# A change to a kernel

A Trainium2 kernel in raw Bass. Each change is traced through the code before it is run; then its result is given, and at the end why.

## The inputs

From the reference program:

~~~python
D_MODEL = 1024
BATCH = 1
SEQ = 512
DEPTH = 2
CTX_LEN = 256
GRID_W = 64
N_EVEN = (DEPTH + 1) // 2
N_ODD = DEPTH // 2
EPS = 1e-6
D_FOURIER = D_MODEL // 2
N_FOURIER_GROUPS = 4
FOURIER_GROUP_DIM = D_FOURIER // N_FOURIER_GROUPS
D_HYENA = D_MODEL // 2
HYENA_EMB_DIM = 33
HYENA_BANDS = (HYENA_EMB_DIM - 1) // 2
HYENA_FILTER_WIDTH = 64
HYENA_TARGET = 1e-2
HYENA_FAST_DECAY_PCT = 0.3
HYENA_SLOW_DECAY_PCT = 1.5
HYENA_MIN_DECAY = math.log(HYENA_TARGET) / HYENA_FAST_DECAY_PCT
HYENA_MAX_DECAY = math.log(HYENA_TARGET) / HYENA_SLOW_DECAY_PCT
MLA_HEADS = 16
Q_LORA_RANK = 256
KV_LORA_RANK = 128
QK_NOPE_DIM = 64
QK_ROPE_DIM = 32
V_HEAD_DIM = 64
QK_HEAD_DIM = QK_NOPE_DIM + QK_ROPE_DIM
ROPE_THETA = 10000.0
Q_BLOCK = 128
D_FF = 2816
N_MEM = 256
DA_HEADS = 4
DA_HEAD_DIM = 64
DA_V_DIM = 2 * DA_HEAD_DIM
DA_WIDTH = DA_HEADS * DA_V_DIM
HG_HEADS = 4
HG_DK = 128
HG_DV = 128
HG_WIDTH = HG_HEADS * HG_DV
HG_CHUNK = 64
HG_MIN_FORGET = 1e-20
MX_HEADS = 4
CONV_W = 3
def setup_inputs(seed=0):
    out = dict(first_inputs(seed))
    for name, value in second_inputs(seed + 1).items():
        if name != "x":
            out[name + "_2"] = value
    return out
def setup_inputs(seed=0):
    import zlib
    import numpy as np
    out = dict(_drawn_inputs(seed))
    spreads = {}
    factors = {'ctx': 3.252,
     'norm1': 7.996,
     'norm2': 33.733,
     'b_mod': 3.244,
     'ffn_conv_b': 64.0,
     'hy_conv_b': 8.0,
     'hy_filt_b1': 8.0,
     'hy_filt_b2': 8.0,
     'hy_filt_b3': 8.0,
     'hy_freq': 8.0,
     'mla_q_a_norm': 63.108,
     'mla_kv_a_norm': 64.0,
     'mla_q_norm': 58.258,
     'mla_k_norm': 64.0,
     'da_lambda_2': 3.129,
     'da_norm_g_2': 33.149,
     'hg_lb_fwd_2': 8.0,
     'hg_lb_bwd_2': 8.0,
     'hg_norm_g_2': 29.293,
     'conv_b_2': 6.651,
     'mem_2': 4.727,
     'w_mem_kv_2': 4.661}
    for name, (base, spread) in spreads.items():
        noise = np.random.default_rng([zlib.crc32(name.encode()), seed]).standard_normal(out[name].shape)
        drawn = base * np.exp(spread * noise) if base else spread * noise
        out[name] = __import__('jax').numpy.asarray(drawn.astype(out[name].dtype))
    for name, factor in factors.items():
        out[name] = (out[name] * factor).astype(out[name].dtype)
    return out
~~~

## The kernel

This version passes the check below. Parts that the changes do not touch are left out, as marked.

~~~python
import math
from contextlib import ExitStack
from functools import partial
from itertools import chain, count
import numpy as np
import concourse.bass as bass
from concourse import mybir
ALU = mybir.AluOpType
ACT = mybir.ActivationFunctionType
AX = mybir.AxisListType.X
F32 = mybir.dt.float32
F32R = mybir.dt.float32r
# ... lines 13 to 15 left out
S = 512
SC = 256
DFF = 2816
FT = DFF // 128
EPS = 1e-6
# ... lines 21 to 31 stand in the diff
               ("ffn_conv_b", 44), ("hy_conv_w", 36), ("hy_conv_b", 12), ("hy_bias", 4),
               ("mla_q_a_norm", 2), ("mla_kv_a_norm", 1), ("ln_in_g_2", 8), ("ln_in_b_2", 8),
               ("hg_lb_fwd_2", 8), ("hg_lb_bwd_2", 8), ("ln1_g_2", 16), ("ln1_b_2", 16),
               ("conv_w_2", 264), ("conv_b_2", 88), ("ln2_g_2", 16), ("ln2_b_2", 16),
               ("filt", 4)]:
    PCOLS[_n] = _at
    _at += _w
NP = _at
ROWS = {"mla_q_norm": 0, "mla_k_norm": 96, "da_norm_g_2": 192, "hg_norm_g_2": 448, "da_lambda_2": 704}
NROW = 1216
class Steps:
# ... lines 43 to 45 left out
    def up(self, *key):
        self.n += 1
        if key:
            assert Steps.counted or key not in self.value, key
            self.value[key] = self.n
        return self.sem, 1
    def at(self, *key):
        if not Steps.counted:
            return self.sem, self.value.get(key, 0)
        return self.sem, self.value[key]
    def now(self):
        return self.sem, self.n
# ... lines 58 to 68 left out
class Banks:
# ... lines 70 to 73 left out
        self.turn, self.holder, self.kept = list(range(8)), [None] * 8, set()
        self.place, self.former, self.pools = {}, {}, {}
    def claim(self, pool, n):
        self.pools[pool] = [x for x in self.turn if x not in self.kept][:n]
        self.kept.update(self.pools[pool])
    def take_in(self, pool, *key):
        b = self.pools[pool].pop(0)
        self.pools[pool].append(b)
        self.former[key], self.holder[b], self.place[key] = self.holder[b], key, b
        return b
    def release(self, pool):
        for b in self.pools.pop(pool):
            self.kept.discard(b)
            self.turn.remove(b)
            self.turn.append(b)
    def take(self, *key):
        b = next(x for x in self.turn if x not in self.kept)
        self.turn.remove(b)
        self.turn.append(b)
        self.former[key], self.holder[b] = self.holder[b], key
        self.place[key] = b
        return b
# ... lines 96 to 103 left out
    def emptied(self, key, steps, *name):
        up = steps.up(*name)
        self.empty[key] = (steps.sem, steps.n)
        return up
    def free(self, *key):
        before = self.former[key]
        if before is None:
            return None, 0
        return self.empty[before] if Steps.counted else (None, 0)
# ... lines 113 to 117 left out
class Engine:
    def __init__(self, e):
        self.e, self.met = e, {}
    def wait_ge(self, sem, value):
        if value > self.met.get(id(sem), 0):
            self.met[id(sem)] = value
            self.e.wait_ge(sem, value)
# ... lines 125 to 139 left out
        self.copy, self.activation, self.mul = e.copy, e.activation, e.mul
# ... lines 141 to 143 left out
        self.tensor_tensor, self.tensor_copy, self.memset = e.tensor_tensor, e.tensor_copy, e.memset
class Ring:
# ... lines 146 to 151 stand in the diff
    def raw(self, src, n, parts=128):
        if self.n == len(self.order):
            self.order.append((src, parts, n))
        self.n += 1
        return self.n - 1
# ... lines 157 to 163 stand in the diff
        self.ask(self.p + SPLITS)
        return self.p - 1
    def here(self, name):
        at = self.beside.setdefault(self.n, [])
        if name not in at:
            at.append(name)
    def ap(self, r):
        src, parts, n = self.order[r]
        return self.tile[0:parts, r % SLOTS, 0:n]
    def landed(self, r):
        return self.sems[r % SLOTS], 16 * (r // SLOTS + 1)
    def frees(self, r, steps, *name):
        up = steps.up(*name)
        self.freed[r] = (steps.sem, steps.n)
        return up
    def frees_too(self, r, steps):
        self.freed[r] = (steps.sem, steps.n)
class Parts:
    def __init__(self, high, low):
        self.high, self.low = high, low
# ... lines 184 to 187 left out
        self.key, self.units = key, units
        self.last, self.kt = units[-1][0], units[-1][2]
class Linear:
    def __init__(self, ring, name):
        self.ring, self.name, self.groups = ring, name, []
    def group(self, key, srcs):
        units = []
        for src, n, k0, k1 in srcs:
# ... lines 196 to 199 left out
    def rows(self, src, n0, n1, kt, per=8, k0=0, kind="n"):
        for n in range(n0, n1):
            self.group((kind, n) if kind != "n" else n,
                       [(src[n][:, (k0 + a) * 128:(k0 + min(a + per, kt)) * 128], (min(a + per, kt) - a) * 128,
                         a, min(a + per, kt)) for a in range(0, kt, per)])
        return self
    def crossed(self, src, n, kt, per):
        units = [[] for _ in range(n)]
# ... lines 208 to 214 left out
    for _ in gen:
        pass
def program(nc, dr, out):
    ctx = ExitStack()
    with ctx:
# ... lines 220 to 223 left out
        X = sb("X", [128, 8, S])
        CX = sb("CX", [128, 8, SC])
        ringt = sb("ring", [128, SLOTS, SLOT])
        pv = sb("pv", [128, NP])
        rows = sb("rows", [128, NROW])
# ... lines 229 to 236 left out
        T = sb("T", [128, NT, 512])
        WH = sb("WH", [128, SPLITS, SLOT], F32R)
        WL = sb("WL", [128, SPLITS, SLOT], F32R)
        base = (nc.sbuf_base + 31) // 32 * 32
        slab = sb("slab", [128, ARENA + 8])
        AR = nc.alloc_sbuf_tensor_at("AR", [128, ARENA], F32, offset=base)
# ... lines 243 to 258 stand in the diff
        def ps(*key):
            return PS[bank.place[key]]
        def col(name, i, parts=128):
            return pv[0:parts, PCOLS[name] + i:PCOLS[name] + i + 1]
# ... lines 263 to 273 left out
        def hx(k):
# ... lines 275 to 280 left out
            return [(dr[name][lead][c][q], 1024, 2 * q, 2 * q + 2) for q in range(4)]
        def ffn_plan(name, wname, dname, i, nst):
# ... lines 283 to 289 stand in the diff
                if p + 1 < len(sizes):
# ... lines 291 to 296 stand in the diff
        L_out = Linear(ring, "fh_out").rows(dr["fh_w_out"], 0, 8, 8)
        L_ffn0 = ffn_plan("ffn0", "ffn_w_up", "ffn_w_down", 0, 2)
        L_a = Linear(ring, "mla_a").rows(dr["mla_w_a"], 0, 3, 8)
        L_o = Linear(ring, "mla_o").rows(dr["mla_w_o"], 0, 8, 8)
        L_ffn1 = ffn_plan("ffn1", "ffn_w_up", "ffn_w_down", 1, 1)
        L_tok, L_mq, L_hg, L_hv, L_mix, L_ffb = [], [], [], [], [], []
        for l_ in range(2):
# ... lines 304 to 308 left out
            L_hg.append(Linear(ring, f"hg{l_}").rows(dr["w_in_feat"][l_], 0, 12, 8))
            t_ = Linear(ring, f"hv{l_}")
            for c_ in (3, 4):
# ... lines 312 to 336 stand in the diff
                ring.rest += 1
# ... lines 338 to 347 stand in the diff
            opened = []
            for g in pair:
                streams = ins(g)
# ... lines 351 to 353 left out
            for k in range(pair[0].kt):
                c = slice(k * 128, k * 128 + 128)
                for g, streams, bs, p in opened:
                    if k == 0:
                        pe.wait_ge(*low_done(p))
                    for i, (get, N, ready) in enumerate(streams):
# ... lines 360 to 362 left out
                        pe.wait_ge(*ready.high(k))
                        pe.matmul(o, WH[:, p % SPLITS, c], get(k)[0], k == 0, False)
                        pe.matmul(o, WL[:, p % SPLITS, c], get(k)[0], False, False)
                for g, streams, bs, p in opened:
                    for i, (get, N, ready) in enumerate(streams):
                        pe.wait_ge(*ready.low(k))
                        m = pe.matmul(PS[bs[i]][:, 0:N], WH[:, p % SPLITS, c], get(k)[1], False, k == g.kt - 1)
                    if k == g.kt - 1:
                        m.then_inc(*split.pe.up("used", p))
                yield
        def unit_pe(pe, L, g, unit, streams, bs, order=None):
            p, k0, k1 = unit
# ... lines 375 to 377 left out
            for k in order:
                c = slice((k - k0) * 128, (k - k0) * 128 + 128)
                high, low = WH[:, p % SPLITS, c], WL[:, p % SPLITS, c]
                first, last = k0 == 0 and k == order[0], k1 == g.kt and k == order[-1]
                for i, (get, N, ready) in enumerate(streams):
                    o = PS[bs[i]][:, 0:N]
                    xh, xl = get(k)
# ... lines 385 to 411 left out
        def linear_pe(pe, L, ins, beside=None, groups=None, front=0):
# ... lines 413 to 520 left out
        COLUMNS = {"in": [(c, j) for c in (4, 5, 6) for j in range(4)],
# ... lines 522 to 633 left out
                pool.tensor_copy(T[:, acc, 0:N], src).then_inc(*nm.g.up("add", name, k))
            else:
                pool.wait_ge(*nm.g.at("add", name, k - 1))
                pool.tensor_tensor(T[:, acc, 0:N], T[:, acc, 0:N], src, ALU.add).then_inc(*nm.g.up("add", name, k))
# ... lines 638 to 642 left out
        def whole_pe(pe, name, N, at, shared=None):
# ... lines 644 to 653 left out
            dve.tensor_scalar(T[:, r, 0:N], ps("sum", name)[:, 0:N], 1.0 / DD, eps, ALU.mult,
                              ALU.add).then_inc(*bank.emptied(("sum", name), nm.v, "ms", name))
# ... lines 656 to 681 left out
            def low(j):
                k, s = items[j]
                if in_pool(sts, k, s, inplace):
                    return
                hi, lo = sts[s].parts(k)
                dve.wait_ge(*nm.a.at("high", name, j))
                dve.scalar_tensor_tensor(lo, part_d(sts, j, k, s, inplace), sts[s].bias(k), hi, ALU.add,
                                         ALU.subtract).then_inc(*nm.v.up("low", name, j))
# ... lines 690 to 698 left out
                root = ps("whole", q.name)[:, 0:q.N] if q.r is None else T[:, q.r, 0:q.N]
# ... lines 700 to 750 left out
        def ln_sums_a(act, q, n, done):
            if n == 0:
                act.activation(spare[:, :], ones[:, 0:1], ACT.Sqrt).then_inc(*nm.a.up())
            act.wait_ge(*done)
            if n >= 2:
                act.wait_ge(*nm.g.at("add", q.name + "2", n - 2))
            act.activation(T[:, 4 + n % 2, :], X[:, n, :], ACT.Square).then_inc(*nm.a.up("square", q.name, n))
        def ln_sums_g(pool, q, n, done):
            if n < 7:
                gather_g(pool, q.name, n, 6, X[:, n, :], S, done)
                gather_g(pool, q.name + "2", n, 7, T[:, 4 + n % 2, :], S, nm.a.at("square", q.name, n))
# ... lines 762 to 786 left out
            dve.scalar_tensor_tensor(t, ps("sum", q.name)[:, 0:128], 1.0 / D, T[:, 2, 0:128], ALU.mult,
                                     ALU.subtract).then_inc(*bank.emptied(("sum", q.name), nm.v))
# ... lines 789 to 794 left out
        def mean_a(act, q):
            act.wait_ge(*nm.pe.at("first total", q.name))
            act.activation(T[:, 2, 0:128], ps("first", q.name)[:, 0:128], ACT.Square, scale=1.0 / D).then_inc(
                *bank.emptied(("first", q.name), nm.a, "square of mean", q.name))
            root_a(act, q.name, 128, 0)
            act.wait_ge(*nm.pe.at("mean", q.name))
            act.mul(T[:, 1, :], ps("mean", q.name)[:, :], 1.0 / D).then_inc(*nm.a.up("mean", q.name))
        def ln_g(pool, q):
            for k in range(OFF, 8):
                pool.wait_ge(*nm.a.at("mean", q.name))
                pool.tensor_tensor(X[:, k, :], X[:, k, :], T[:, 1, :], ALU.subtract).then_inc(*nm.g.up("off", q.name, k))
# ... lines 806 to 841 left out
        def conv_a(act, steps, name, dst, src, w1, b):
            act.activation(dst, src, ACT.Identity, scale=w1, bias=b).then_inc(*steps.up("conv", *name))
# ... lines 844 to 953 left out
        ORDER = ((0, 0), (0, 1), (1, 0))
# ... lines 955 to 1106 left out
            dve.reciprocal(sm[:, 192:200], ps("sizes")[:, 0:8]).then_inc(*bank.emptied(("sizes",), hy.v, "rn"))
# ... lines 1108 to 1342 left out
        def out_v(dve):
            for k in range(4, 8):
                for s in range(2):
                    hi, lo = halves[s](k)
                    dve.wait_ge(*trn.a.at("y", k, s))
                    dve.tensor_tensor(lo, y_of(k, s), hi, ALU.subtract).then_inc(*trn.v.up("low", k, s))
            for g in L_out.groups:
                residual_v(dve, L_out, g, g.key, 2, 0, 2)
        def out_g(pool):
            for s in (1, 0):
                for k in range(4):
                    hi, lo = halves[s](k)
                    pool.wait_ge(*trn.a.at("y", k, s))
                    pool.tensor_tensor(lo, y_of(k, s), hi, ALU.subtract).then_inc(*trn.g.up("low", k, s))
            for g in L_out.groups:
                rest_to(pool, g.last + 2)
                residual_g(pool, g.key, ["n1x", "n1c"])
            rest_to(pool, g.last + 3)
# ... lines 1361 to 1367 stand in the diff
        def gate_tile(L, n, s, val_conv):
            N = (S, SC)[s]
            return T[:, (2 * n + s) % 4 if L.nst == 2 else n % 2 if val_conv else n % 4, 0:N]
        def ffn_pe(pe, L, ready, beside=None):
            def ins(g):
                if g.key[0] == "up":
                    return [(halves[s], (S, SC)[s], ready(s)) for s in range(L.nst)]
                o = L.bounds[g.key[0]]
                return [(lambda k, s=s: hidden(L, o + k, s), (S, SC)[s],
                         lambda k, s=s: [fw.v.at("low", L.name, o + k, s)]) for s in range(L.nst)]
            linear_pe(pe, L, ins, beside, front=2)
        def ffn_a(act, L, cw, cb, val_conv, down_a, end=lambda: None, beside=iter(())):
            slots = 8 if L.nst == 2 else 12
            for x, g in enumerate(L.groups):
# ... lines 1382 to 1384 left out
                kind, nn = g.key
# ... lines 1386 to 1388 left out
                n, val = nn // 2, nn % 2
# ... lines 1390 to 1413 left out
        def ffn_v(dve, L, cw, val_conv, down_v, beside=iter(())):
# ... lines 1415 to 1433 left out
                        dve.tensor_tensor(d, d, d2, ALU.mult).then_inc(*fw.v.up("gated", L.name, n, s))
# ... lines 1435 to 1445 left out
        def ffn_g(pool, L, down_g, end=lambda: None):
# ... lines 1447 to 1452 left out
        def is_final(L, g):
            return g.key[0] == len(L.sizes) - 1
        def ffn1_v(dve, L, beside=iter(())):
            def down(dve, L, g):
                residual_v(dve, L, g, g.key[1], 5, L.i, L.nst)
            ffn_v(dve, L, lambda j, n: col("ffn_conv_w", 66 * L.i + 22 * j + n), False, down, beside)
        def ffn1_a(act, L, sums, beside=iter(())):
            def down(act, L, g):
                if is_final(L, g):
                    residual_a(act, L, g, g.key[1], sums)
# ... lines 1463 to 1465 left out
            def down(pool, L, g):
                if is_final(L, g):
                    residual_g(pool, g.key[1], sums)
            ffn_g(pool, L, down)
        def last_ffn_a(act, L, q, cw, cb, val_conv, beside=iter(())):
            def down(act, L, g):
                if is_final(L, g):
                    ln_sums_a(act, q, g.key[1], lin.v.at("res", L.name, g.key, 0))
            ffn_a(act, L, cw, cb, val_conv, down, lambda: mean_a(act, q), beside)
        def last_ffn_g(pool, L, q):
            def down(pool, L, g):
                if is_final(L, g):
                    ln_sums_g(pool, q, g.key[1], lin.v.at("res", L.name, g.key, 0))
            ffn_g(pool, L, down, lambda: ln_g(pool, q))
# ... lines 1480 to 1502 left out
            def ready(s):
                return parts_done("n2", sts, s)
# ... lines 1505 to 1902 left out
        def latent(heads, last_mod, front, turn, back, values, high, banks=lambda: None, end=lambda i: None):
# ... lines 1904 to 1984 left out
            def high(k):
                if k:
                    lat_low_v(dve, k - 1)
# ... lines 1988 to 1992 left out
            def high(k):
                if k < 6:
                    lat_high_a(act, k)
# ... lines 1996 to 2114 left out
        def ln_a(act, q, between=lambda: None, casts=0):
# ... lines 2116 to 2375 left out
        TOTS = {1: 4096, 2: 8192, 4: 4096, 8: 5632, 16: 6400, 32: 26624, 64: 26816, 128: 26912}
# ... lines 2377 to 2729 left out
        def mix_pe(pe, l):
            L, streams = L_mix[l], [(mixed, S, lambda k: [trn.v.at("mix", l, k)])]
# ... lines 2732 to 2755 left out
        def mix_g(pool, l, q):
            rest_to(pool, L_mix[l].groups[0].units[0][0] + 2)
            for g in L_mix[l].groups:
                rest_to(pool, g.last + 2)
# ... lines 2760 to 2772 stand in the diff
        ins_of = [ln_in, ln_2[0]]
        def tensor(pe):
            pe.wait_ge(*lds["ident"])
            pe.wait_ge(*st0.g.at("ones"))
# ... lines 2777 to 2801 left out
            for l in range(2):
                ready = parts_done(ins_of[l].name, [ins_of[l]], 0, True)
# ... lines 2804 to 2820 left out
                ln_pe(pe, ln_1[l], lin.v.at("res", L_mix[l].name, 7, 0))
                if l == 0:
                    mem_keys_pe(pe, 1, lambda: whole_pe(pe, ln_1[0].name, S, 0))
# ... lines 2824 to 2836 stand in the diff
            dve.wait_ge(*lds["masks"])
            dve.tensor_copy(masks[:, :], buf(20480, 640).bitcast(I32)).then_inc(*st0.v.up("masks"))
# ... lines 2839 to 2941 left out
        def gpsimd(pool):
            pool.memset(cs[:, :, :], 0.0).then_inc(*st0.g.up("zero"))
            pool.memset(ones[:, :], 1.0).then_inc(*st0.g.up("ones"))
# ... lines 2945 to 2958 left out
            for l in range(2):
# ... lines 2960 to 2962 left out
                rest_to(pool, g.last + 3)
                recur_in_g(pool, l)
# ... lines 2965 to 2971 stand in the diff
            sp.dma_start(X[:, :, :], dr["xT"]).then_inc(*lds["x"])
            sp.dma_start(CX[:, :, :], dr["ctxT"]).then_inc(*lds["cx"])
            sp.dma_start(buf(20480, 640).bitcast(I32), dr["masks"]).then_inc(*lds["masks"])
            for r in range(len(ring.order) + 1):
                for name in ring.beside.get(r, ()):
                    if name == "inputs":
                        sp.dma_start(rows[:, :], dr["rows"]).then_inc(*lds["rows"])
# ... lines 2979 to 2981 left out
                        sp.dma_start(wf[0:64, :], dr["filt_w"]).then_inc(*lds["fw"])
                        sp.dma_start(tabs, dr["rope1f"].rearrange("p (a b) -> p a b", a=4)).then_inc(*lds["rope"])
                    elif name == "cond in":
                        sp.wait_ge(*nm.a.at("high", "n0", 15))
                        sp.wait_ge(*nm.v.at("low", "n0", 14))
                        sp.wait_ge(*nm.g.at("low", "n0", 15))
# ... lines 2988 to 3047 left out
    for L in (S, SC):
# ... lines 3049 to 3062 left out
    for s_, L in enumerate((S, SC)):
# ... lines 3064 to 3111 left out
    arr["rows"] = _np.tile(_np.concatenate([a[n].reshape(-1) for n in ROWS])[None, :], (128, 1))
# ... lines 3113 to 3120 left out
    fw = _np.zeros((64, 192), _np.float32)
# ... lines 3122 to 3146 left out
    arr["w_down"] = tiled(a["w_down_2"])
    nc = _bacc.Bacc("TRN2", target_bir_lowering=False, num_devices=1, dynamic_dma_scratch_size=1024)
    arrays, dr = {}, {}
# ... lines 3150 to 3152 left out
        dr[name] = nc.dram_tensor(f"in_{name}", v.shape, _mybir.dt.from_np(v.dtype), kind="ExternalInput").ap()
# ... lines 3154 to 3158 left out
~~~

## The check

Each version is built for the chip and then run in the instruction-level simulator with its race detector on. The run must end, and the outputs must be finite and agree with the reference within bounds. A version can fail by a data race, a semaphore race, a deadlock, NaN or inf, wrong values, a read of memory that it has not written, or a refusal by the build. The simulator fills memory that was never written with NaN and refuses most reads of bytes that still belong to an earlier tile.

## Change 1, to the kernel above

~~~diff
--- before.py
+++ after.py
@@ -21,11 +21,12 @@
 LN_EPS = 1e-5
 GUESS = 1597463007.0
 ALPHA = 4.0 ** 0.25
-SLOTS = 9
+SLOTS = 8
 SPLITS = 3
 SLOT = 1024
 NT = 8
-ARENA = 27200
+ARENA = 28224
+FRONT = 2
 PCOLS = {}
 _at = 0
 for _n, _w in [("c", 8), ("c_ctx", 8), ("norm1", 16), ("norm2", 16), ("b_mod", 96), ("ffn_conv_w", 132),
@@ -146,6 +147,7 @@
     def __init__(self, tile, sems):
         self.tile, self.sems, self.splits = tile, sems, []
         self.order, self.place, self.freed, self.beside = [], {}, {}, {}
+        self.made, self.carried, self.named = {}, {}, {}
         self.start()
     def start(self):
         self.n, self.p, self.asked, self.cast, self.rest = 0, 0, 0, 0, 0
@@ -157,7 +159,10 @@
     def ask(self, upto):
         while self.asked < min(upto, len(self.splits)):
             src, n = self.splits[self.asked]
-            self.place[self.asked] = self.raw(src, n)
+            for key, tile in self.carried.get(self.asked, ()):
+                self.named[key] = self.raw(tile, SLOT)
+            if src is not None:
+                self.place[self.asked] = self.raw(src, n)
             self.asked += 1
     def next(self):
         self.p += 1
@@ -243,16 +248,19 @@
         FR = nc.alloc_sbuf_tensor_at("FR", [128, 12, 2, 512], F32R, offset=base)
         HX = nc.alloc_sbuf_tensor_at("HX", [128, 8, 2, S], F32R, offset=base + 4 * 12288)
         HC = nc.alloc_sbuf_tensor_at("HC", [128, 8, 2, SC], F32R, offset=base + 4 * 20480)
+        XF = [nc.alloc_sbuf_tensor_at(f"XF{k}", [128, 2, 4, 256], F32R, offset=base + 4 * o)
+              for k, o in enumerate((10240, 20480, 22528, 25600))]
         PS = [ctx.enter_context(nc.psum_tensor(f"ps{i}", [128, 512], F32)) for i in range(8)]
         bank = Banks()
         ring = Ring(ringt, [sem(f"ring{i}_landed") for i in range(SLOTS)])
         works = {}
         for w_ in ("split", "mod", "norm", "lin", "filt", "four", "hyena", "ffn", "mla", "att", "turn", "da", "mem",
-                   "hgrn", "start"):
+                   "hgrn", "start", "seven"):
             works[w_] = Work(sem, w_)
         split, mod, nm, lin, filt, four = (works[x] for x in ("split", "mod", "norm", "lin", "filt", "four"))
         hy, fw, mla, att, trn, da, mem, hg, st0 = (works[x] for x in ("hyena", "ffn", "mla", "att", "turn", "da", "mem",
                                                                      "hgrn", "start"))
+        sv = works["seven"]
         lds = {}
         for x in ("pv", "ident", "x", "cx", "rows", "masks", "pos", "invf", "z", "fw", "rope", "cond in", "cond late", "mem0", "mem1"):
             lds[x] = (sem(f"{x}_landed"), 16)
@@ -283,7 +291,7 @@
             sizes = [6, 6, 5, 5] if nst == 2 else [11, 11]
             L = Linear(ring, name)
             L.sizes, L.bounds, L.nst, L.i = sizes, [sum(sizes[:p]) for p in range(len(sizes) + 1)], nst, i
-            L.down_last = []
+            L.down_last, L.slots = [], 12 if nst == 1 else 8
             up, down = dr[wname][i], dr[dname][i]
             for p in range(len(sizes)):
                 L.rows(up, 2 * (L.bounds[p] + (p > 0)), 2 * L.bounds[p + 1], 8, kind="up")
@@ -291,6 +299,42 @@
                     L.rows(up, 2 * L.bounds[p + 1], 2 * L.bounds[p + 1] + 2, 8, kind="up")
                 L.rows(down, 0, 8, sizes[p], per=6, k0=L.bounds[p], kind=p)
                 L.down_last.append(L.groups[-1].last)
+            return L
+        def seven_plan(name, wname, dname, i):
+            L = Linear(ring, name)
+            L.sizes, L.nst, L.i, L.slots = [3, 4, 5, 5, 5], 1, i, 10
+            L.bounds = [sum(L.sizes[:p]) for p in range(len(L.sizes) + 1)]
+            up, down = dr[wname][i], dr[dname][i]
+            L.rows(up, 0, 2 * FRONT, 8, kind="up")
+            L.unit, L.downs, L.down_last = {}, {}, []
+            def made(kind, j, n, loads=()):
+                p = L.unit[kind, j] = len(ring.splits)
+                ring.splits.append((None, n))
+                ring.made[p] = (L, kind, j)
+                if loads:
+                    ring.carried[p] = [((L.name, x), up[x]) for j_ in loads for x in (2 * j_, 2 * j_ + 1)]
+            rows = [(x, n) for x in range(len(L.sizes)) for n in range(8)]
+            def some(at, n):
+                for _ in range(n):
+                    x, row = rows.pop(0)
+                    L.rows(down, row, row + 1, L.sizes[x], per=6, k0=L.bounds[x], kind=x)
+                    L.downs.setdefault(at, []).append(L.groups[-1])
+                    if row == 7:
+                        L.down_last.append(L.groups[-1].last)
+            after = dict(zip(range(4, 22), (2, 2, 2, 2, 2, 2, 2, 1, 1, 2, 2, 2, 1, 1, 1, 1, 1, 1)))
+            for j in range(FRONT, FT + 1):
+                if j < FT:
+                    made("11", j, 512, range(j, min(j + 2, FT)) if j == FRONT else range(j + 1, min(j + 2, FT)))
+                if j > FRONT:
+                    made("3 12", j - 1, 1024)
+                if j < FT:
+                    made("1 2", j, 1024)
+                else:
+                    some("between", 1)
+                if j > FRONT:
+                    made("4 22", j - 1, 1024)
+                some(j, after.get(j, 0))
+            some("end", len(rows))
             return L
         L_in = Linear(ring, "fh_in").rows(dr["fh_w_in"], 0, 2, 8)
         L_in.rows(dr["fh_w_in"], 4, 16, 8).rows(dr["fh_w_in"], 2, 4, 8)
@@ -312,25 +356,50 @@
                 t_.group(c_, chunk("w_in_tok", l_, c_))
             L_hv.append(t_)
             L_mix.append(Linear(ring, f"mix{l_}").crossed(dr["w_out"][l_], 2, 12, 6).rows(dr["w_out"][l_], 2, 8, 12, per=6))
-            L_ffb.append(ffn_plan(f"ffb{l_}", "w_up", "w_down", l_, 1))
+            L_ffb.append(seven_plan(f"ffb{l_}", "w_up", "w_down", l_))
         in_vector = {p + 2 for t_ in L_hv for g_ in t_.groups for p, _, _ in g_.units}
+        in_vector |= {p for p, (_, kind, _) in ring.made.items() if kind == "1 2"}
+        def raw_tiles(L, j):
+            return ring.named.get((L.name, 2 * j), 0), ring.named.get((L.name, 2 * j + 1), 0)
+        def unit_source(p):
+            if p not in ring.made:
+                r = ring.place.get(p, 0)
+                return ring.ap(r), ring.landed(r)
+            L, kind, j = ring.made[p]
+            gate, val = raw_tiles(L, j)
+            if kind == "11":
+                return ring.ap(gate)[:, 0:512], ring.landed(gate)
+            if kind == "3 12":
+                return ring.ap(gate), sv.v.at("sum 3", L.name, j)
+            if kind == "1 2":
+                return T[:, 4:6, :].rearrange("p a b -> p (a b)"), sv.v.at("sum 2", L.name, j)
+            return ring.ap(val), sv.v.at("sum 4", L.name, j)
+        def low_up(steps, p):
+            if p not in ring.made:
+                return ring.frees(ring.place.get(p, 0), steps, "low", p)
+            up = steps.up("low", p)
+            L, kind, j = ring.made[p]
+            if kind == "4 22":
+                for r in raw_tiles(L, j):
+                    ring.frees_too(r, steps)
+            return up
         def low_done(p):
             return (split.v if p in in_vector else split.g).at("low", p)
         def rest_v(dve, p):
-            n, r = ring.splits[p][1], ring.place.get(p, 0)
+            n = ring.splits[p][1]
             dve.wait_ge(*split.a.at("high", p))
-            dve.tensor_tensor(WL[:, p % SPLITS, 0:n], ring.ap(r), WH[:, p % SPLITS, 0:n],
-                              ALU.subtract).then_inc(*ring.frees(r, split.v, "low", p))
+            dve.tensor_tensor(WL[:, p % SPLITS, 0:n], unit_source(p)[0], WH[:, p % SPLITS, 0:n],
+                              ALU.subtract).then_inc(*low_up(split.v, p))
         def cast_to(act, upto):
             while ring.cast <= min(upto, len(ring.splits) - 1):
                 p = ring.cast
                 ring.cast += 1
                 n = ring.splits[p][1]
-                r = ring.place.get(p, 0)
-                act.wait_ge(*ring.landed(r))
+                src, ready = unit_source(p)
+                act.wait_ge(*ready)
                 if p >= SPLITS:
                     act.wait_ge(*split.pe.at("used", p - SPLITS))
-                act.copy(WH[:, p % SPLITS, 0:n], ring.ap(r)).then_inc(*split.a.up("high", p))
+                act.copy(WH[:, p % SPLITS, 0:n], src).then_inc(*split.a.up("high", p))
         def rest_to(pool, upto):
             while ring.rest <= min(upto, len(ring.splits) - 1):
                 p = ring.rest
@@ -338,10 +407,9 @@
                 if p in in_vector:
                     continue
                 n = ring.splits[p][1]
-                r = ring.place.get(p, 0)
                 pool.wait_ge(*split.a.at("high", p))
-                pool.tensor_tensor(WL[:, p % SPLITS, 0:n], ring.ap(r), WH[:, p % SPLITS, 0:n],
-                                   ALU.subtract).then_inc(*ring.frees(r, split.g, "low", p))
+                pool.tensor_tensor(WL[:, p % SPLITS, 0:n], unit_source(p)[0], WH[:, p % SPLITS, 0:n],
+                                   ALU.subtract).then_inc(*low_up(split.g, p))
         def pair_pe(pe, L, ins, pair):
             last_of(pair_pieces_pe(pe, L, ins, pair))
         def pair_pieces_pe(pe, L, ins, pair):
@@ -1361,7 +1429,7 @@
         F2 = FR[:, :, :, :].rearrange("p a b c -> p (a b c)").rearrange("p (s x) -> p s x", s=8)
         def hidden(L, n, s):
             if L.nst == 1:
-                return FR[:, n % 12, 0, :], FR[:, n % 12, 1, :]
+                return FR[:, n % L.slots, 0, :], FR[:, n % L.slots, 1, :]
             if s == 0:
                 return F2[:, n % 8, 0:512], F2[:, n % 8, 512:1024]
             return F2[:, n % 8, 1024:1280], F2[:, n % 8, 1280:1536]
@@ -2760,13 +2828,294 @@
                 ln_sums_g(pool, q, g.key, lin.v.at("res", L_mix[l].name, g.key, 0))
             ln_g(pool, q)
             rest_to(pool, g.last + 3)
+        BLOCKS = X[:, :, :].rearrange("p a (h b) -> p (a h) b", h=2)
+        RAWF = buf(6144, 4, 1024)
+        F1, F3, F2S, F4 = range(4)
+        def raw_form(k, f, n=1):
+            return RAWF[:, k, f * 256:(f + n) * 256]
+        def forms_v(dve, q):
+            for k in range(4):
+                dve.wait_ge(*nm.a.at("kept", q.name, k + 4))
+                b12, b21, b22 = BLOCKS[:, 2 * k + 1, :], BLOCKS[:, 2 * k + 8, :], BLOCKS[:, 2 * k + 9, :]
+                dve.tensor_tensor(raw_form(k, F1, 2).rearrange("p (a b) -> p a b", a=2), BLOCKS[:, 2 * k:2 * k + 10:9, :],
+                                  b12.unsqueeze(1).to_broadcast([128, 2, 256]), ALU.subtract).then_inc(*sv.v.up())
+                dve.wait_ge(*sv.v.now())
+                dve.scalar_tensor_tensor(raw_form(k, F2S), raw_form(k, F1), -1.0, b22, ALU.mult,
+                                         ALU.subtract).then_inc(*sv.v.up())
+                dve.wait_ge(*sv.v.now())
+                dve.scalar_tensor_tensor(raw_form(k, F4), raw_form(k, F2S), -1.0, b21, ALU.mult,
+                                         ALU.subtract).then_inc(*sv.v.up("forms", q.name, k))
+        def forms_a(act, q):
+            for k in range(4):
+                act.wait_ge(*sv.v.at("forms", q.name, k))
+                act.copy(XF[k][:, 0, :, :].rearrange("p a b -> p (a b)"), raw_form(k, 0, 4)).then_inc(
+                    *sv.a.up("forms", q.name, k))
+        def forms_g(pool, q):
+            for k in range(4):
+                pool.wait_ge(*sv.a.at("forms", q.name, k))
+                pool.tensor_tensor(XF[k][:, 1, :, :].rearrange("p a b -> p (a b)"), raw_form(k, 0, 4),
+                                   XF[k][:, 0, :, :].rearrange("p a b -> p (a b)"), ALU.subtract).then_inc(
+                    *sv.g.up("forms", q.name, k))
+        def block_of(r, c):
+            return lambda k: (HX[:, k + 4 * r, 0, c * 256:c * 256 + 256], HX[:, k + 4 * r, 1, c * 256:c * 256 + 256])
+        def form_of(f):
+            return lambda k: (XF[k][:, 0, f, :], XF[k][:, 1, f, :])
+        def product_pe(pe, p, at, out, x, ready=None, opens=None):
+            for k in range(4):
+                c = slice(at + k * 128, at + k * 128 + 128)
+                high, low = WH[:, p % SPLITS, c], WL[:, p % SPLITS, c]
+                xh, xl = x(k)
+                if ready is not None:
+                    for done in ready(k):
+                        pe.wait_ge(*done)
+                if k == 0 and opens == "whole bank":
+                    pe.matmul(out[0], high, HX[:, 0, 0, :], True, False)
+                else:
+                    pe.matmul(out[1], high, xh, k == 0 and opens == "half", False)
+                pe.matmul(out[1], high, xl, False, False)
+                m = pe.matmul(out[1], low, xh, False, k == 3)
+            return m
+        def left(b):
+            return PS[b][:, :], PS[b][:, 0:256]
+        def right(b):
+            return PS[b][:, :], PS[b][:, 256:512]
+        def seven_pe(pe, L, q, ready):
+            name = L.name
+            def formed(k):
+                return [sv.g.at("forms", q.name, k)]
+            def begin(kind, j):
+                p = L.unit[kind, j]
+                assert ring.next() == p
+                pe.wait_ge(*low_done(p))
+                return p
+            def down(g):
+                o = L.bounds[g.key[0]]
+                streams = [(lambda k: hidden(L, o + k, 0), S, lambda k: [fw.v.at("low", name, o + k, 0)])]
+                bs = [bank.take(name, g.key, 0)]
+                for unit in g.units:
+                    unit_pe(pe, L, g, unit, streams, bs)
+            ups = [g for g in L.groups if g.key[0] == "up"]
+            linear_pe(pe, L, lambda g: [(hx, S, ready)], groups=ups, front=2)
+            bank.claim("gate", 3)
+            bank.claim("val", 2)
+            bank.claim("five", 1)
+            A, B, C = {}, {}, {}
+            for i in range(FRONT, FT + 1):
+                j = i - 1
+                if i < FT:
+                    A[i], B[i] = bank.take_in("gate", "gate", name, i), bank.take_in("val", "val", name, i)
+                    C[i] = bank.take_in("five", "five", name, i)
+                    p = begin("11", i)
+                    if i < FRONT + 2:
+                        pe.wait_ge(*bank.free("val", name, i))
+                        pe.matmul(PS[B[i]][:, :], WH[:, p % SPLITS, 0:128], HX[:, 0, 0, :], True, True)
+                    pe.wait_ge(*bank.free("gate", name, i))
+                    product_pe(pe, p, 0, left(A[i]), block_of(0, 0), None, "whole bank").then_inc(*split.pe.up("used", p))
+                if j >= FRONT:
+                    p = begin("3 12", j)
+                    pe.wait_ge(*sv.a.at("copy 2", name, j))
+                    product_pe(pe, p, 0, right(B[j]), form_of(F3), formed).then_inc(*sv.pe.up("product 7", name, j))
+                    pe.wait_ge(*sv.v.at("five right", name, j))
+                    product_pe(pe, p, 512, left(A[j]), block_of(1, 0)).then_inc(*split.pe.up("used", p))
+                if i < FT:
+                    p = begin("1 2", i)
+                    pe.wait_ge(*bank.free("five", name, i))
+                    product_pe(pe, p, 0, left(C[i]), form_of(F1), formed, "half").then_inc(
+                        *sv.pe.up("product 5", name, i))
+                    pe.wait_ge(*sv.a.at("copy 1", name, i))
+                    product_pe(pe, p, 512, right(B[i]), form_of(F2S), formed).then_inc(*split.pe.up("used", p))
+                else:
+                    for g in L.downs["between"]:
+                        down(g)
+                if j >= FRONT:
+                    p = begin("4 22", j)
+                    product_pe(pe, p, 0, right(A[j]), block_of(1, 1)).then_inc(*sv.pe.up("product 3", name, j))
+                    pe.wait_ge(*sv.v.at("five both", name, j))
+                    product_pe(pe, p, 512, left(B[j]), form_of(F4), formed).then_inc(*split.pe.up("used", p))
+                for g in L.downs.get(i, ()):
+                    down(g)
+            for pool in ("five", "val", "gate"):
+                bank.release(pool)
+            for g in L.downs["end"]:
+                down(g)
+        def gate_bank(L, i):
+            return ps("gate", L.name, i)
+        def val_bank(L, i):
+            return ps("val", L.name, i)
+        def five(i):
+            return T[:, 6, i % 2 * 256:i % 2 * 256 + 256]
+        def seven_a(act, L, cw, cb, qf, q):
+            name = L.name
+            def high(n):
+                if n >= L.slots:
+                    x = max(x for x in range(len(L.sizes)) if L.bounds[x] <= n - L.slots)
+                    act.wait_ge(*split.pe.at("used", L.down_last[x]))
+                act.wait_ge(*fw.v.at("gated", name, n, 0))
+                src = T[:, n % 2, :] if n < FRONT else gate_bank(L, n)[:, :]
+                act.copy(hidden(L, n, 0)[0], src).then_inc(*fw.a.up("high", name, n, 0))
+            def used(kind, j):
+                return split.pe.at("used", L.unit[kind, j])
+            def down(g):
+                cast_to(act, g.last + 2)
+                if is_final(L, g):
+                    ln_sums_a(act, q, g.key[1], lin.v.at("res", name, g.key, 0))
+                cast_to(act, g.last + 3)
+            forms_a(act, qf)
+            for g in [g for g in L.groups if g.key[0] == "up"]:
+                n, val = g.key[1] // 2, g.key[1] % 2
+                cast_to(act, g.last + 2)
+                act.wait_ge(*split.pe.at("used", g.last))
+                conv_a(act, fw.a, (name, g.key[1], 0), T[:, 2 * val + n % 2, :], ps(name, g.key, 0)[:, :],
+                       cw(1, n + FT * val), cb(n + FT * val))
+                cast_to(act, g.last + 3)
+                if not val:
+                    act.wait_ge(*fw.v.at("conv", name, 2 * n, 0))
+                    act.activation(T[:, n % 2, :], T[:, n % 2, :], ACT.Silu).then_inc(*fw.a.up("silu", name, n, 0))
+            for i in range(FRONT, FT + 1):
+                j = i - 1
+                if FRONT < i < FT:
+                    cast_to(act, L.unit["11", i] + 3)
+                high(i - 2)
+                if i == FRONT:
+                    cast_to(act, L.unit["11", i] + 3)
+                if i < FT:
+                    act.wait_ge(*used("11", i))
+                    if i >= FRONT + 2:
+                        act.wait_ge(*bank.free("val", name, i))
+                    act.copy(val_bank(L, i)[:, 256:512], gate_bank(L, i)[:, 0:256]).then_inc(*sv.a.up("copy 1", name, i))
+                if j >= FRONT:
+                    act.wait_ge(*sv.pe.at("product 7", name, j))
+                    act.copy(val_bank(L, j)[:, 0:256], val_bank(L, j)[:, 256:512]).then_inc(*sv.a.up("copy 3", name, j))
+                    cast_to(act, L.unit["3 12", j] + 3)
+                if i < FT:
+                    act.wait_ge(*sv.pe.at("product 5", name, i))
+                    if i >= FRONT + 2:
+                        act.wait_ge(*sv.v.at("five both", name, i - 2))
+                    act.copy(five(i), ps("five", name, i)[:, 0:256]).then_inc(
+                        *bank.emptied(("five", name, i), sv.a, "copy 5", name, i))
+                    act.wait_ge(*used("1 2", i))
+                    act.copy(gate_bank(L, i)[:, 256:512], val_bank(L, i)[:, 256:512]).then_inc(
+                        *sv.a.up("copy 2", name, i))
+                    cast_to(act, L.unit["1 2", i] + 3)
+                else:
+                    for g in L.downs["between"]:
+                        down(g)
+                if j >= FRONT:
+                    act.wait_ge(*sv.pe.at("product 3", name, j))
+                    act.wait_ge(*fw.v.at("low", name, j - 2, 0))
+                    conv_a(act, fw.a, (name, 2 * j, 0), T[:, j % 2, :], gate_bank(L, j)[:, :], cw(1, j), cb(j))
+                    cast_to(act, L.unit["4 22", j] + 3)
+                    act.wait_ge(*used("4 22", j))
+                    act.wait_ge(*sv.v.at("five both", name, j))
+                    conv_a(act, fw.a, (name, 2 * j + 1, 0), T[:, 2 + j % 2, :], val_bank(L, j)[:, :], cw(1, FT + j),
+                           cb(FT + j))
+                    act.wait_ge(*fw.v.at("conv", name, 2 * j, 0))
+                    act.activation(gate_bank(L, j)[:, :], T[:, j % 2, :], ACT.Silu).then_inc(
+                        *fw.a.up("silu", name, j, 0))
+                for g in L.downs.get(i, ()):
+                    down(g)
+            high(FT - 1)
+            for g in L.downs["end"]:
+                cast_to(act, g.last + 2)
+                if is_final(L, g):
+                    ln_sums_a(act, q, g.key[1], lin.v.at("res", name, g.key, 0))
+            mean_a(act, q)
+            cast_to(act, g.last + 3)
+        def seven_v(dve, L, cw, qf, down_v):
+            name = L.name
+            def taps(n, val, src, key, d):
+                dve.wait_ge(*fw.a.at("conv", name, 2 * n + val, 0))
+                dve.scalar_tensor_tensor(d[:, 1:S], src[:, 0:S - 1], cw(0, FT * val + n), d[:, 1:S], ALU.mult,
+                                         ALU.add).then_inc(*fw.v.up())
+                dve.wait_ge(*fw.v.now())
+                up = fw.v.up("conv", name, 2 * n + val, 0) if key is None else bank.emptied(
+                    key, fw.v, "conv", name, 2 * n + val, 0)
+                dve.scalar_tensor_tensor(d[:, 0:S - 1], src[:, 1:S], cw(2, FT * val + n), d[:, 0:S - 1], ALU.mult,
+                                         ALU.add).then_inc(*up)
+            def low(n):
+                hi, lo = hidden(L, n, 0)
+                dve.wait_ge(*fw.a.at("high", name, n, 0))
+                if n < FRONT:
+                    dve.tensor_tensor(lo, T[:, n % 2, :], hi, ALU.subtract).then_inc(*fw.v.up("low", name, n, 0))
+                else:
+                    dve.tensor_tensor(lo, gate_bank(L, n)[:, :], hi, ALU.subtract).then_inc(
+                        *bank.emptied(("gate", name, n), fw.v, "low", name, n, 0))
+            def sums_1_2(j):
+                gate, val = raw_tiles(L, j)
+                dve.wait_ge(*ring.landed(val))
+                dve.tensor_tensor(T[:, 4, :], ring.ap(val)[:, 0:512], ring.ap(val)[:, 512:1024], ALU.add).then_inc(
+                    *sv.v.up("sum 1", name, j))
+                dve.wait_ge(*ring.landed(gate))
+                dve.wait_ge(*sv.v.at("sum 1", name, j))
+                dve.tensor_tensor(T[:, 5, :], T[:, 4, :], ring.ap(gate)[:, 0:512], ALU.add).then_inc(
+                    *sv.v.up("sum 2", name, j))
+            def sums_3_4(j):
+                gate, val = raw_tiles(L, j)
+                dve.wait_ge(*low_done(L.unit["11", j]))
+                dve.tensor_tensor(ring.ap(gate)[:, 0:512], ring.ap(gate)[:, 0:512], ring.ap(val)[:, 0:512],
+                                  ALU.add).then_inc(*sv.v.up("sum 3", name, j))
+                dve.wait_ge(*sv.v.at("sum 3", name, j))
+                dve.tensor_tensor(ring.ap(val)[:, 0:512], T[:, 5, :], ring.ap(gate)[:, 512:1024],
+                                  ALU.add).then_inc(*sv.v.up("sum 4", name, j))
+            sums_1_2(FRONT)
+            forms_v(dve, qf)
+            for n in range(FRONT):
+                for val in range(2):
+                    key = (name, ("up", 2 * n + val), 0)
+                    taps(n, val, ps(*key), key, T[:, 2 * val + n % 2, :])
+                dve.wait_ge(*fw.v.now())
+                dve.wait_ge(*fw.a.at("silu", name, n, 0))
+                dve.tensor_tensor(T[:, n % 2, :], T[:, n % 2, :], T[:, 2 + n % 2, :], ALU.mult).then_inc(
+                    *fw.v.up("gated", name, n, 0))
+            for i in range(FRONT, FT + 1):
+                j = i - 1
+                if i < FT:
+                    rest_v(dve, L.unit["1 2", i])
+                low(i - 2)
+                if j >= FRONT:
+                    dve.wait_ge(*sv.a.at("copy 3", name, j))
+                    dve.wait_ge(*sv.a.at("copy 5", name, j))
+                    dve.tensor_tensor(val_bank(L, j)[:, 256:512], val_bank(L, j)[:, 256:512], five(j), ALU.add).then_inc(
+                        *sv.v.up("five both", name, j))
+                if i < FT:
+                    sums_3_4(i)
+                if i + 1 < FT:
+                    sums_1_2(i + 1)
+                if i < FT:
+                    dve.wait_ge(*sv.a.at("copy 2", name, i))
+                    dve.wait_ge(*sv.a.at("copy 5", name, i))
+                    dve.tensor_tensor(gate_bank(L, i)[:, 256:512], gate_bank(L, i)[:, 256:512], five(i),
+                                      ALU.add).then_inc(*sv.v.up("five right", name, i))
+                else:
+                    for g in L.downs["between"]:
+                        down_v(dve, L, g)
+                if j >= FRONT:
+                    taps(j, 0, gate_bank(L, j), None, T[:, j % 2, :])
+                    taps(j, 1, val_bank(L, j), ("val", name, j), T[:, 2 + j % 2, :])
+                    dve.wait_ge(*fw.v.now())
+                    dve.wait_ge(*fw.a.at("silu", name, j, 0))
+                    dve.scalar_tensor_tensor(gate_bank(L, j)[:, :], T[:, 2 + j % 2, :], -1.0, gate_bank(L, j)[:, :],
+                                             ALU.mult, ALU.mult).then_inc(*fw.v.up("gated", name, j, 0))
+                for g in L.downs.get(i, ()):
+                    down_v(dve, L, g)
+            low(FT - 1)
+            for g in L.downs["end"]:
+                down_v(dve, L, g)
+        def seven_g(pool, L, qf, q):
+            forms_g(pool, qf)
+            for g in L.downs["end"]:
+                rest_to(pool, g.last + 2)
+                if is_final(L, g):
+                    ln_sums_g(pool, q, g.key[1], lin.v.at("res", L.name, g.key, 0))
+            ln_g(pool, q)
+            rest_to(pool, g.last + 3)
         def ffb_v(dve, l, kept):
             def down(dve, L, g):
                 plus_v(dve, L, g, g.key[1], g.key[0] == 0, kept)
-            ffn_v(dve, L_ffb[l], lambda j, n: col("conv_w_2", 132 * l + 44 * j + n), True, down)
+            seven_v(dve, L_ffb[l], lambda j, n: col("conv_w_2", 132 * l + 44 * j + n), ln_1[l], down)
         def ffb_a(act, l):
-            last_ffn_a(act, L_ffb[l], ln_2[l], lambda j, n: col("conv_w_2", 132 * l + 44 * j + n),
-                       lambda n: col("conv_b_2", 44 * l + n), True)
+            seven_a(act, L_ffb[l], lambda j, n: col("conv_w_2", 132 * l + 44 * j + n),
+                    lambda n: col("conv_b_2", 44 * l + n), ln_1[l], ln_2[l])
         ln_in = ln_stream("ln_in", "ln_in_g_2", "ln_in_b_2", 0)
         ln_1 = [ln_stream(f"ln1_{l}", "ln1_g_2", "ln1_b_2", 8 * l) for l in range(2)]
         ln_2 = [ln_stream(f"ln2_{l}", "ln2_g_2", "ln2_b_2", 8 * l) for l in range(2)]
@@ -2824,13 +3173,16 @@
                 else:
                     whole_pe(pe, ln_1[1].name, S, 0)
                 ready1 = parts_done(ln_1[l].name, [ln_1[l]], 0, True)
-                ffn_pe(pe, L_ffb[l], lambda s: ready1)
+                seven_pe(pe, L_ffb[l], ln_1[l], ready1)
                 ln_pe(pe, ln_2[l], lin.v.at("res", L_ffb[l].name, L_ffb[l].groups[-1].key, 0))
                 if l == 0:
                     mem_values_pe(pe, 1, lambda: whole_pe(pe, ln_2[0].name, S, 0))
             whole_pe(pe, ln_2[1].name, S, 0)
         def vector(dve):
             dve.wait_ge(*lds["pv"])
+            for l in range(2):
+                b = pv[:, PCOLS["conv_b_2"] + 44 * l + FT + FRONT:PCOLS["conv_b_2"] + 44 * l + 2 * FT]
+                dve.tensor_scalar(b, b, -1.0, None, ALU.mult).then_inc(*st0.v.up("bias", l))
             dve.wait_ge(*lds["ident"])
             dve.tensor_reduce(pick[:, :], ident[:, :].rearrange("p (g s) -> p s g", g=4), AX,
                               ALU.add).then_inc(*mod.v.up("pick"))
@@ -2965,7 +3317,7 @@
                 none_ = Nothing()
                 recurrence(none_, none_, lambda lev, h: level_g(pool, l, lev, h), none_, none_, lambda h: iter(()), none_)
                 mix_g(pool, l, ln_1[l])
-                last_ffn_g(pool, L_ffb[l], ln_2[l])
+                seven_g(pool, L_ffb[l], ln_1[l], ln_2[l])
         def sync(sp):
             sp.dma_start(pv[:, :], dr["pv"]).then_inc(*lds["pv"])
             sp.dma_start(ident[:, :], dr["ident"]).then_inc(*lds["ident"])
~~~

### Trace

1. The diff, in order.
- Constants: `SLOTS` 9→8, `ARENA` 27200→28224, `FRONT = 2`.
- `Ring`: `made`, `carried`, `named`; `ask` loads carried tiles and skips units without a source.
- `XF`: four F32R tiles at words 10240, 20480, 22528, 25600. A new `Work` "seven".
- `L.slots` replaces 12 in `hidden`; `seven_plan` lays out units `"11"`, `"3 12"`, `"1 2"`, `"4 22"` and the down rows.
- `unit_source`, `low_up`: casts and lows take sums from ring slots or T[4:6].
- `forms_*`, `seven_pe/a/v/g`: seven products per pair, using 3 gate, 2 val and 1 five banks.
- `vector` negates part of `conv_b_2`; the four callers change.

2. Space. The ring loses 1024 words × 4 = 4096 bytes per partition; the slab gains 1024 × 4 = 4096. Net zero. Each XF has 2·4·256 = 2048 words: 10240–12288, 20480–22528, 22528–24576, 25600–27648, inside 28224. Hidden slots 0–9 use 10·1024 words, ending at 10240, so XF0 is clear of them. HX is 12288–20480. RAWF is 6144–10240, hidden slots 6–9: `high(6)` waits for gated 6, which descends from products that waited for `sv.g.at("forms", ...)`, after every RAWF read. Other tenants of 20480–27648 at that time are in left-out lines.

3. Is the algebra right? Slice `2*k:2*k+10:9` gives blocks 2k and 2k+9, for k=3 blocks 6 and 15 of 16. So F1 = b11−b12, F3 = b22−b12, F2S = b12−b11−b22, F4 = b11−b12+b22−b21. With val weights negated, Winograd's S1 = −sum1, S2 = −sum2, S3 = A11+A21 = sum3 and S4 = A12+sum2 = sum4. Then P5 = sum1·F1, P6 = sum2·F2S, P7 = sum3·F3, and −P4 = A22·F4. The banks collect gate left P1+P2, gate right P1+P6+P5+P3, val right P1+P6+P7+P5, val left P1+P6+P7+A22·F4. These are the gate and minus val. The bias slice from FT+2 to 2·FT is negated, and gated multiplies by −1.0. Pairs 0 and 1 take the ordinary path with an unchanged bias. Signs agree.

4. Do matmuls accumulate onto ACT-written halves? The Trainium skill's PSUM page says engine writes leave `has_written` alone and a flagless matmul adds only where the bit is set. Gate: `"whole bank"` opens with 512 columns, setting every bit. Val: for i=2 and 3 a 512-column matmul sets both banks' bits. The pool holds those two banks to the end, and no later matmul there has the first flag. Five opens its half afresh and only columns 0–255 are read. The seed survives correctly.

5. Same-bank overlap. Gate i: PE finishes `"11"`; ACT copy 1 reads; copy 2 waits for used `"1 2"`; DVE five right waits for copy 2; PE's P2 waits for five right; ACT conv waits for product 3; DVE taps wait for conv; silu waits for fw conv; gated waits for silu; high for gated; low for high and empties the bank. Val: P6 waits copy 1, copy 2 waits used, product 7 waits copy 2, copy 3 waits product 7, five both waits copy 3, P4 waits five both, conv waits used `"4 22"` and five both. Reuse at i≥4 is guarded by ACT's `bank.free("val")`. Five: PE waits for `bank.free("five")`, met by copy 5. Each handover is ordered.

6. T tiles. sum 1 of i+1 overwrites T[4] after `rest_v` of `"1 2"`, i, which waited for ACT's cast. T[5] is read by sum 4, and sum 2 of i+1, which overwrites it, first waits for sum 1 of i+1, issued after sum 4 on the same queue; sum 4's read of T[5] is covered because that cast waited for sum 2. T[6] half i%2: copy 5 waits for five both of i−2, and five right of i−2 precedes it on DVE. T[j%2]: conv waits for low j−2. ACT's final sums reuse T[4:6] only in the end groups, after the residual. No gap.

To be exact: sum 4 reads T[5]; it writes the val slot.

7. Ring slots. Sum 3 overwrites gate[0:512] after `low_done("11")`. Both slots are freed by the low of `"4 22"`, on Pool, after cast `"3 12"`, its low, and cast `"4 22"`, which waited for sum 4. Counting from the first up: ups 0–3, g2 v2 g3 v3 4–7, g4 v4 8–9, g5 v5 10–11, downs 12–13, g6 v6 14–15, downs 16–17, g7 v7 18–19. Tile 12 needs g2, freed in trip 3; tile 16 needs g4, freed in trip 5 before its use; tile 18 needs g5, freed in trip 6. DVE wants g7 in trip 6: could that be a cycle? The cast of `"4 22"`, 5 sits in ACT's `cast_to(L.unit["11", 6] + 3)` and needs sum 4 of trip 5 and used `"11"`, 6, which needs low(3) of DVE's trip 5. Nothing later in trip 6 is needed. In the one-down stretch, v13 needs g11, freed in trip 12, when it is wanted. v15 needs g13 in trip 14 likewise.

8. First and last trips. At i=2 the cast reaches `"3 12"`, 2, needing sum 3, which follows low(0), which needs high(0); that is issued before the cast for i=2. At i=3 the cast reaches `"4 22"`, 2, needing sum 4 of trip 2 and used `"11"`, 3; both come. At i=22 `high(20)` uses gated 20 from trip 21, `"between"` fills the missing unit, and the cast of `"4 22"`, 21 needs sum 4 and used of the down row, both from trip 21.

9. Hidden reuse and down rows. Bounds are 0,3,7,12,17,22. The `after` list sums to 28, between 1, end 11: 40 = 5·8. Chunk 0 begins at i=4 with low(2), chunk 1 at 8 with low(6), chunk 2 at 13 with low(11), chunk 3 at 18 with low(16). high(10) is in trip 12 and chunk 0 ends at 7; high(13) in 15, chunk 1 ends at 12; high(17) in 19, chunk 2 ends at 17. Final rows are all in the end list, matching the `is_final` handling. Two banks stay for downs; the wait on a reused one belongs to `unit_pe`, whose lines are left out.

10. Operands. Every DVE instruction has at most one PSUM tensor; Pool touches only SBUF; PSUM writes are fp32. The bias negation waits for `lds["pv"]`, and ACT's convs follow DVE through many waits. `forms_v` waits for `kept` k+4, later than k on ACT's steps; what `kept` writes is left out.

11. The riskiest new access is the flagless accumulation onto ACT-copied halves of the val bank, closed by the whole-bank opener at i=2 and 3. The ring order with one slot fewer also closes. What remains uncertain is the arena's unprinted tenants and the value in X at `kept`. No printed line yields a fault, so the forecast is a pass.

Verdict before the run: it passes the check (chance of passing: 75 in 100).

### Result

The version passed the check. It also gave the right result on a Trainium2 chip.

## Why change 1 passed

A near version failed with a data race:

~~~text
PsumBankConflict: PSUM bank conflict (core 0): PE WRITE(ps2) and the earlier DVE WRITE(ps2) both use PSUM bank 2, partitions 0-31, and nothing orders them: the earlier instruction is DVE instruction #1811 and engine PE is only synchronized with DVE instructions through #1807.
Prior Instruction I-23083 : DVE TensorTensor wait:S[seven_scalar]>=7 out=[dt.float32@ps2_set+256:[[512, 128], [1, 256]]] in=[dt.float32@ps2_set+256:[[512, 128], [1, 256]], dt.float32@T_set+3072:[[4096, 128], [1, 256]]] op=AluOpType.add  update:S[seven_vector]++1
[cut]
~~~

From that version to this one:

~~~diff
--- before.py
+++ after.py
@@ -2916,4 +2916,5 @@
                     pe.wait_ge(*sv.a.at("copy 2", name, j))
                     product_pe(pe, p, 0, right(B[j]), form_of(F3), formed).then_inc(*sv.pe.up("product 7", name, j))
+                    pe.wait_ge(*sv.v.at("five right", name, j))
                     product_pe(pe, p, 512, left(A[j]), block_of(1, 0)).then_inc(*split.pe.up("used", p))
                 if i < FT:
@@ -2929,7 +2930,6 @@
                 if j >= FRONT:
                     p = begin("4 22", j)
-                    pe.wait_ge(*sv.v.at("five right", name, j))
                     product_pe(pe, p, 0, right(A[j]), block_of(1, 1)).then_inc(*sv.pe.up("product 3", name, j))
-                    pe.wait_ge(*sv.a.at("copy 3", name, j))
+                    pe.wait_ge(*sv.v.at("five both", name, j))
                     product_pe(pe, p, 512, left(B[j]), form_of(F4), formed).then_inc(*split.pe.up("used", p))
                 for g in L.downs.get(i, ()):
~~~

The easiest break is two engines in one PSUM bank on different columns. P2, `product_pe(pe, p, 512, left(A[j]), block_of(1, 0))`, writes columns 0–255 of the gate bank. DVE's "five right" adds `five(i)` into columns 256–511 of that bank. The Trainium skill's PSUM page says a collision is by bank and quadrant, not by address; the message applies the same rule. `pe.wait_ge(*sv.v.at("five right", name, j))` before P2 orders them.

The near version had that wait two units later, before P3 (the `"1 2"` unit of the next pair lies between), so P2 could meet the add. Its message fits. `S[seven_scalar]>=7` is four form copies, then copy 1, copy 5 and copy 2 of pair 2; `T_set+3072` is row 6 (6·512), the even half. I-23083 is thus the gate add of pair 2. The PE instruction is not named, but P2 is the only PE write to that gate bank after copy 2 and before the near version's wait at P3.

The diff also replaces P4's wait on "copy 3" with "five both". P4 writes val left while "five both" writes val right, the same hazard; no message shown reached it (not run). This version also gave the right result on a chip.

The trace in hindsight. The forecast was right. Step 5 decided it: "PE's P2 waits for five right" and "P4 waits five both" are exactly the two waits the near version lacked. Recounted: 4096 bytes lost and gained; XF3 ending at 27648 of 28224; tile 18 over g5; v13 (tile 42) over g11; v15 (tile 49) over g13; 28 + 1 + 11 = 40 down rows. The result settles, for this check, the doubts left on unprinted lines: other tenants of 20480–27648 (step 2), the bank wait in `unit_pe` (step 9), and what `kept` puts in X (step 10).

To carry over. When a change lets several engines build halves of one PSUM bank, check that each PE write into either half waits for the other engine's last access to that bank, even where the columns are disjoint.
